# A change to a kernel

A Trainium2 kernel in Tile. Each change is traced through the code before it is run; then its result is given, and at the end why.

## The inputs

From the reference program:

~~~python
D_MODEL = 2048
BATCH = 1
SEQ = 256
DEPTH = 2
MIX_WIDTH = D_MODEL
DN_HEADS = 8
DN_HEAD_DIM = 128
DN_WIDTH = DN_HEADS * DN_HEAD_DIM
DN_CHUNK = 64
SHORT_CONV = 4
POOL_WINDOWS = (2, 4, 8, 16)
POOL_GROUPS = len(POOL_WINDOWS)
POOL_WIDTH = MIX_WIDTH - DN_WIDTH
POOL_GROUP_DIM = POOL_WIDTH // POOL_GROUPS
EVEN_IN = 4 * DN_WIDTH + 2 * DN_HEADS + POOL_WIDTH
CONF_WIDTH = D_MODEL
CONF_WIN = 31
D_FF = 4 * D_MODEL
N_EVEN = (DEPTH + 1) // 2
N_ODD = DEPTH // 2
EPS = 1e-6
kernel_name = 'hybrid_deltanet_pool_conformer_trunk'
_drawn_inputs = setup_inputs
def setup_inputs(seed: int = 0) -> dict:
    key = jax.random.key(seed)
    ks = jax.random.split(key, 24)
    f32 = jnp.float32
    def nrm(k, shape, fan_in):
        return jax.random.normal(k, shape, f32) * fan_in ** -0.5
    def gain(k, shape):
        return 1.0 + 0.05 * jax.random.normal(k, shape, f32)
    dt = jnp.exp(jax.random.uniform(ks[9], (N_EVEN, DN_HEADS), f32, math.log(1e-3), math.log(1e-1)))
    return {
        'x': jax.random.normal(ks[0], (BATCH, SEQ, D_MODEL), f32),
        'norm_mix_pre': gain(ks[1], (DEPTH, D_MODEL)),
        'norm_mix_post': gain(ks[2], (DEPTH, D_MODEL)),
        'norm_mlp_pre': gain(ks[3], (DEPTH, D_MODEL)),
        'norm_mlp_post': gain(ks[4], (DEPTH, D_MODEL)),
        'even_w_in': nrm(ks[5], (N_EVEN, D_MODEL, EVEN_IN), D_MODEL),
        'even_conv': nrm(ks[6], (N_EVEN, SHORT_CONV, 3 * DN_WIDTH), SHORT_CONV),
        'even_a_log': jnp.log(jax.random.uniform(ks[8], (N_EVEN, DN_HEADS), f32, 1.0, 16.0)),
        'even_dt_bias': dt + jnp.log(-jnp.expm1(-dt)),
        'even_dn_norm': gain(ks[10], (N_EVEN, DN_HEAD_DIM)),
        'even_pool_w': nrm(ks[11], (N_EVEN, POOL_GROUPS, POOL_GROUP_DIM, POOL_GROUP_DIM), POOL_GROUP_DIM),
        'even_pool_scale': gain(ks[12], (N_EVEN, POOL_WIDTH)),
        'even_w_out': nrm(ks[13], (N_EVEN, MIX_WIDTH, D_MODEL), MIX_WIDTH),
        'odd_w_in': nrm(ks[14], (N_ODD, D_MODEL, 2 * CONF_WIDTH), D_MODEL),
        'odd_dw': nrm(ks[15], (N_ODD, CONF_WIN, CONF_WIDTH), CONF_WIN),
        'odd_dw_b': 0.02 * jax.random.normal(ks[16], (N_ODD, CONF_WIDTH), f32),
        'odd_ln_g': gain(ks[17], (N_ODD, CONF_WIDTH)),
        'odd_ln_b': 0.02 * jax.random.normal(ks[18], (N_ODD, CONF_WIDTH), f32),
        'odd_w_out': nrm(ks[19], (N_ODD, CONF_WIDTH, D_MODEL), CONF_WIDTH),
        'mlp_w_up': nrm(ks[20], (DEPTH, D_MODEL, D_FF), D_MODEL),
        'mlp_w_down': nrm(ks[21], (DEPTH, D_FF, D_MODEL), D_FF),
    }
def setup_inputs(seed=0):
    import zlib
    import numpy as np
    out = dict(_drawn_inputs(seed))
    spreads = {}
    factors = {'odd_dw_b': 2.668, 'odd_ln_b': 5.446}
    for name, (base, spread) in spreads.items():
        noise = np.random.default_rng([zlib.crc32(name.encode()), seed]).standard_normal(out[name].shape)
        drawn = base * np.exp(spread * noise) if base else spread * noise
        out[name] = __import__('jax').numpy.asarray(drawn.astype(out[name].dtype))
    for name, factor in factors.items():
        out[name] = (out[name] * factor).astype(out[name].dtype)
    return out
~~~

## The kernel

This version passes the check below.

~~~python
from contextlib import ExitStack
import concourse.bass as bass
import concourse.tile as tile
from concourse import mybir
from concourse._compat import with_exitstack
F32 = mybir.dt.float32
F32R = mybir.dt.float32r
AF = mybir.ActivationFunctionType
ALU = mybir.AluOpType
PSUM = bass.MemoryType.PSUM
P = 128
SEQ = 256
D = 2048
KT = D // P
HEADS = 8
EPS = 1e-6
BIG = 1e30
WINDOWS = (2, 4, 8, 16)
LEVELS = (4, 8, 16, 32, 64)
V_MIX_PRE, V_MLP_PRE = 0, 32
V_CONV = 64
V_DNN = V_CONV + 96
V_PSC = V_DNN + 1
V_DW = V_PSC + 8
V_DWB = V_DW + 32 * KT
V_LNG = V_DWB + KT
V_LNB = V_LNG + KT
V_COLS = V_LNB + KT
ALL, HI, LO = slice(0, 2 * SEQ), slice(0, SEQ), slice(SEQ, 2 * SEQ)
PAD = 31
ROW = PAD + SEQ
@with_exitstack
def trunk_kernel(ctx: ExitStack, tc: tile.TileContext, x_in, xT, vec, posts, ab, cst, msk, inv,
                 ew, eba, epw, ewo, ow, owo, mu, md, out):
    nc = tc.nc
    cp = ctx.enter_context(tc.tile_pool(name="cp", bufs=1))
    wp = ctx.enter_context(tc.tile_pool(name="wp", bufs=3))
    sp = ctx.enter_context(tc.tile_pool(name="sp", bufs=2))
    pp = ctx.enter_context(tc.tile_pool(name="pp", bufs=4, space=PSUM))
    dp = ctx.enter_context(tc.tile_pool(name="dp", bufs=2, space=bass.MemoryType.DRAM))
    def operand_b():
        halves = [cp.tile([P, KT // 2, 2 * SEQ], F32R, tag=f"op_b{i}", name=f"op_b{i}") for i in range(2)]
        return lambda k, sl: halves[k // (KT // 2)][:, k % (KT // 2), sl]
    op_a_tile = cp.tile([P, KT, 2 * SEQ], F32R, name="op_a")
    def op_a(k, sl):
        return op_a_tile[:, k, sl]
    vecs = cp.tile([P, V_COLS], F32, name="vecs")
    csts = cp.tile([P, 6, P], F32, name="csts")
    abs_ = cp.tile([P, 16], F32, name="abs_")
    invs = cp.tile([P, 4, 16], F32, name="invs")
    msks = cp.tile([P, 9, P], mybir.dt.uint8, name="msks")
    ident, triu, ones, pos, neg, blk = (csts[:, i, :] for i in range(6))
    mhalf = cp.tile([P, 1], F32, name="mhalf")
    nc.gpsimd.memset(mhalf, -0.5)
    def big(shape, dt=F32):
        return cp.tile(shape, dt, tag="big", name="big")
    def v(col, n=1):
        return vecs[:, col:col + n]
    def sc(shape, tag, dt=F32, bufs=2, pool=sp):
        return pool.tile(shape, dt, tag=tag, name=tag, bufs=bufs)
    def bank(tag):
        return pp.tile([P, 2 * SEQ], F32, tag=tag, name=tag, bufs=4 if tag == "mm" else 2)
    def act(out_, in_, func=AF.Identity, scale=1.0, bias=0.0, **kw):
        return nc.scalar.activation(out_, in_, func, bias=bias, scale=scale, **kw)
    def stt(out_, a, s, b, op0=ALU.mult, op1=ALU.mult):
        return nc.vector.scalar_tensor_tensor(out_, a, s, b, op0=op0, op1=op1)
    def pin(ins):
        return tc.keep_in_program_order(ins)
    def mm(ps, lhsT, rhs, start=True, stop=True):
        nc.tensor.matmul(ps, lhsT, rhs, start=start, stop=stop)
    def pair(ap):
        return ap.rearrange("p (c t) -> p c t", c=2)
    def both(mask):
        return mask.unsqueeze(1).to_broadcast([P, 2, P])
    spare_pool, turn = [None], [0]
    def load(src, pinned=False):
        pool, extra = wp, {}
        turn[0] = (turn[0] + 1) % 4
        if turn[0] == 0 and spare_pool[0] is not None:
            pool, extra = spare_pool[0], {"bufs": 1}
        w = wp.tile([P, D], F32, tag="w", name="w", bufs=2)
        nc.sync.dma_start(w, src)
        wh = pool.tile([P, D], F32R, tag="wh", name="wh", **extra)
        wl = pool.tile([P, D], F32R, tag="wl", name="wl", **extra)
        ins = nc.scalar.copy(wh, w)
        if pinned:
            pin(ins)
        def low(pinned=False):
            ins = nc.vector.tensor_sub(wl, w, wh.bitcast(F32))
            if pinned:
                pin(ins)
            return wh, wl
        return low
    def weights(src):
        return load(src)() if isinstance(src, bass.AP) else src
    def merged(ps, wh, wl, op, n):
        for k in range(n):
            a = wh[:, k * P:(k + 1) * P]
            mm(ps, a, op(k, HI), start=k == 0, stop=False)
            mm(ps, a, op(k, LO), start=False, stop=False)
            mm(ps, wl[:, k * P:(k + 1) * P], op(k, HI), start=False, stop=k == n - 1)
    def gemm(src, op):
        wh, wl = weights(src)
        ps = bank("mm")
        merged(ps[:, :SEQ], wh, wl, op, KT)
        return ps[:, :SEQ]
    def gemm2(src, op):
        wh, wl = weights(src)
        ps = bank("mm")
        for k in range(KT):
            mm(ps, wh[:, k * P:(k + 1) * P], op(k, ALL), start=k == 0, stop=False)
            mm(ps[:, :SEQ], wl[:, k * P:(k + 1) * P], op(k, HI), start=False, stop=k == KT - 1)
        s = sc([P, SEQ], "hl")
        nc.scalar.copy(s, ps[:, SEQ:])
        return ps[:, :SEQ], s
    def gemm_t(srcs, op, order=(0, 1, 2, 3)):
        ps = [bank("mm"), bank("mm")]
        for q in order:
            wh, wl = weights(srcs[q])
            for kk in range(4):
                k = 4 * q + kk
                h, l = wh[:, 512 * kk:512 * kk + 512], wl[:, 512 * kk:512 * kk + 512]
                for c in range(2):
                    xh, xl = (op(k, slice(s + c * P, s + (c + 1) * P)) for s in (0, SEQ))
                    mm(ps[c], xh, h, start=k == 4 * order[0], stop=False)
                    mm(ps[c], xh, l, start=False, stop=False)
                    mm(ps[c], xl, h, start=False, stop=k == 4 * order[-1] + 3)
        return ps
    def split(op, k, src, scale=1.0):
        first = act(op(k, HI), src, scale=scale)
        hi = op(k, HI).bitcast(F32)
        if isinstance(scale, float):
            return first, nc.vector.tensor_sub(op(k, LO), src, hi)
        return first, stt(op(k, LO), src, scale, hi, op1=ALU.subtract)
    def rsqrt(dst, m):
        nc.gpsimd.tensor_tensor(dst, m, mhalf.to_broadcast(m.shape), op=ALU.pow)
        return dst
    def spread(col):
        ps = bank("sm")
        for c in range(2):
            mm(ps[:, c * P:(c + 1) * P], col[:, c:c + 1].to_broadcast([P, P]), ident)
        r = sc([P, SEQ], "rrow")
        nc.scalar.copy(r, ps[:, :SEQ])
        return r
    def channel_sums(acc):
        ps = bank("sm")
        for c in range(2):
            mm(ps[:, c * P:(c + 1) * P], acc[:, c * P:(c + 1) * P], ones)
        return pair(ps[:, :SEQ])[:, :, 0]
    def mean(src, scale, add):
        m = sc([P, 2], "mc", bufs=4)
        nc.vector.tensor_scalar(m, src, scale, add, op0=ALU.mult, op1=ALU.add)
        return m
    def square_into(acc, src, first, pool):
        if first:
            act(acc, src, AF.Square)
        else:
            s = sc([P, SEQ], "sq", pool=pool)
            act(s, src, AF.Square)
            nc.vector.tensor_add(acc, acc, s)
    def gains(i, pool):
        g = pool.tile([P, D], F32, tag="gains", name="gains", bufs=1)
        nc.sync.dma_start(g, posts[i:i + 1, :].to_broadcast([P, D]))
        return g
    def reload(src, pool):
        x = pool.tile([P, 2, D], F32, name="x")
        for c in range(2):
            nc.sync.dma_start(x[:, c, :], src[:, c, :])
        return x
    def post_norm(x, mix, rr, g_next=None, ahead=()):
        def update(lo, hi):
            for c in range(2):
                xs = x[:, c, lo * P:hi * P]
                pin(stt(xs, mix[:, c, lo * P:hi * P], rr[:, c:c + 1], xs, op1=ALU.add))
                if g_next is None:
                    nc.sync.dma_start(out[:, c, lo * P:hi * P], xs)
        def operand(lo, hi):
            for k in range(lo, hi):
                ps = bank(("sm", "ch")[k % 2])
                for c in range(2):
                    nc.tensor.transpose(ps[:, c * P:(c + 1) * P], x[:, c, k * P:(k + 1) * P], ident)
                for ins in split(op_a, k, ps[:, :SEQ], scale=v(g_next + k)):
                    pin(ins)
        if g_next is None:
            for b in range(4):
                update(4 * b, 4 * b + 4)
            return
        parts = ((0, 2), (2, 4), (4, 8), (8, 12), (12, 16))
        ready = [weights(src) for src in ahead[:-1]]
        last = load(ahead[-1], pinned=True)
        update(*parts[0])
        for i, part in enumerate(parts):
            if i + 1 < len(parts):
                update(*parts[i + 1])
            operand(*part)
            if i == 1:
                ready.append(last(pinned=True))
        return ready
    def rms(ss):
        s = sc([P, 2], "mc", bufs=4)
        pin(nc.vector.tensor_reduce(s, ss, axis=mybir.AxisListType.X, op=ALU.add))
        m = sc([P, 2], "mc", bufs=4)
        pin(nc.vector.tensor_scalar(m, s, 1.0 / D, EPS, op0=ALU.mult, op1=ALU.add))
        return rsqrt(sc([P, 2], "rc"), m)
    def mean_square(x, junk):
        ss = sc([P, 2], "mc", bufs=4)
        for c in range(2):
            pin(act(junk[:, c, :], x[:, c, :], AF.Square, accum_out=ss[:, c:c + 1]))
        return mean(ss, 1.0 / D, EPS)
    def project_out(src, op_b, g, order):
        mix = big([P, 2, D])
        ss = sc([P, 2, 4], "ss8")
        for b in range(4):
            ps = gemm_t(src[b], op_b, order)
            for c in range(2):
                j = sc([P, 512], "j5")
                act(j, ps[c], AF.Square, accum_out=ss[:, c, b:b + 1])
            for c in range(2):
                if b == 3 and c == 1:
                    rr = rms(ss)
                ins = nc.vector.tensor_mul(mix[:, c, 512 * b:512 * b + 512], ps[c], g[:, 512 * b:512 * b + 512])
                if b == 3:
                    pin(ins)
        return mix, rr
    def mlp(layer, r2, g, ready):
        mix = big([P, 2, D])
        ss = sc([P, 2, 4], "ss8")
        for piece in range(4):
            op_b = operand_b()
            for n in range(KT):
                hh, s = gemm2(ready.pop(0) if ready else mu[layer, piece * KT + n], op_a)
                h = sc([P, SEQ], "h")
                nc.vector.tensor_add(h, hh, s)
                f = sc([P, SEQ], "f")
                stt(f, h, 0.0, h, op0=ALU.max)
                split(op_b, n, f)
            for b in range(4):
                ps = gemm_t(md[layer, piece, b], op_b)
                for c in range(2):
                    m = mix[:, c, 512 * b:512 * b + 512]
                    if piece == 0:
                        nc.scalar.copy(m, ps[c])
                        continue
                    nc.vector.tensor_add(m, ps[c], m)
                    if piece == 3:
                        j = sc([P, 512], "j5")
                        act(j, m, AF.Square, scale=r2[:, c:c + 1], accum_out=ss[:, c, b:b + 1])
                if piece == 3:
                    for c in range(2):
                        m = mix[:, c, 512 * b:512 * b + 512]
                        if b == 3 and c == 1:
                            rr = rms(ss)
                        ins = stt(m, m, r2[:, c:c + 1], g[:, 512 * b:512 * b + 512])
                        if b == 3:
                            pin(ins)
        return mix, rr
    def first_operand(ep):
        acc = sc([P, SEQ], "acc", pool=ep, bufs=1)
        xqs = []
        for i in range(4):
            xq = sc([P, 4, SEQ], "xq", pool=ep, bufs=4)
            nc.sync.dma_start(xq, xT[:, 4 * i:4 * i + 4, :])
            xqs.append(xq)
        for k in range(KT):
            split(op_a, k, xqs[k // 4][:, k % 4, :], scale=v(V_MIX_PRE + k))
        for k in range(KT):
            square_into(acc, xqs[k // 4][:, k % 4, :], k == 0, ep)
        mraw = ep.tile([P, 9, P], F32, name="mraw", bufs=1)
        nc.gpsimd.dma_start(mraw, msk)
        nc.gpsimd.tensor_copy(msks, mraw)
        return spread(rsqrt(sc([P, 2], "rc"), mean(channel_sums(acc), 1.0 / D, EPS)))
    def gate_weights():
        w = wp.tile([P, D], F32, tag="w", name="w", bufs=2)
        nc.sync.dma_start(w[:, :KT * 16], eba)
        wv = w[:, :KT * 16].rearrange("p (k m) -> p k m", m=16)
        wh = wp.tile([P, D], F32R, tag="wh", name="wh")
        wl = wp.tile([P, D], F32R, tag="wl", name="wl")
        nc.vector.memset(wh.bitcast(F32), 0.0)
        nc.gpsimd.memset(wl.bitcast(F32), 0.0)
        whv = wh.rearrange("p (k m) -> p k m", m=P)[:, :, :16]
        nc.scalar.copy(whv, wv)
        nc.vector.tensor_sub(wl.rearrange("p (k m) -> p k m", m=P)[:, :, :16], wv, whv.bitcast(F32))
        return wh, wl
    def gates(r, wh, wl, ep):
        ps = bank("mm")
        merged(ps[:, :SEQ], wh, wl, op_a, KT)
        row = sc([16, SEQ], "t1", pool=ep)
        nc.vector.tensor_mul(row, ps[:16, :SEQ], r[:16, :])
        pt = bank("sm")
        for c in range(2):
            nc.tensor.transpose(pt[:, 16 * c:16 * c + 16], row[:, c * P:(c + 1) * P], ident[:16, :16])
        bt = sc([P, 2, 16], "bt", pool=ep, bufs=1)
        nc.vector.tensor_copy(bt, pt[:, :32].rearrange("p (c j) -> p c j", c=2))
        def small(tag):
            return sc([P, 2, HEADS], tag, pool=ep, bufs=1)
        al = sc([P, HEADS], "al", pool=ep, bufs=1)
        act(al, abs_[:, :HEADS], AF.Exp)
        beta, nbeta, g = small("beta"), small("nbeta"), small("g")
        act(beta, bt[:, :, :HEADS], AF.Exp, scale=-1.0)
        nc.vector.tensor_scalar_add(beta, beta, 1.0)
        nc.vector.reciprocal(beta, beta)
        nc.vector.tensor_scalar_mul(nbeta, beta, -1.0)
        a, e, z, z2, q = small("ga"), small("ge"), small("gz"), small("gz2"), small("gq")
        nc.vector.tensor_add(a, bt[:, :, HEADS:], abs_[:, HEADS:].unsqueeze(1).to_broadcast([P, 2, HEADS]))
        stt(e, a, -1.0, a, op1=ALU.max)
        act(e, e, AF.Exp, scale=-1.0)
        nc.vector.tensor_scalar_add(z, e, 2.0)
        nc.vector.reciprocal(z, z)
        nc.vector.tensor_mul(z, z, e)
        nc.vector.tensor_mul(z2, z, z)
        nc.vector.tensor_scalar_mul(q, z2, 1.0 / 17.0)
        for n in (15, 13, 11, 9, 7, 5, 3):
            stt(q, q, 1.0 / n, z2, op0=ALU.add)
        stt(q, q, 1.0, z, op0=ALU.add)
        nc.vector.tensor_scalar_max(a, a, 0.0)
        stt(a, q, 2.0, a, op1=ALU.add)
        stt(g, a, -1.0, al.unsqueeze(1).to_broadcast([P, 2, HEADS]))
        gf = g.rearrange("p c h -> p (c h)")
        ps = bank("sm")
        mm(ps[:, :16], triu, gf)
        mm(ps[:, 16:32], ones, gf)
        gc, ngc, eg, ek, be = small("gc"), small("ngc"), small("eg"), small("ek"), small("be")
        gcv = ps[:, :16].rearrange("p (c h) -> p c h", c=2)
        nc.vector.tensor_copy(gc, gcv)
        nc.vector.tensor_scalar_mul(ngc, gcv, -1.0)
        nc.vector.tensor_add(ek, ps[:, 16:32].rearrange("p (c h) -> p c h", c=2), ngc)
        act(eg, gc, AF.Exp)
        act(ek, ek, AF.Exp)
        nc.vector.tensor_mul(be, beta, eg)
        em = big([P, 2, HEADS, 2, P])
        for h in range(HEADS):
            ps = bank("sm")
            for c in range(2):
                mm(ps[:, c * P:(c + 1) * P], g[:, c, h:h + 1].to_broadcast([P, P]), triu)
            for i, mask in enumerate((pos, neg)):
                t = sc([P, 2, P], "t2", pool=ep, bufs=3)
                nc.vector.tensor_add(t, pair(ps[:, :SEQ]), both(mask))
                for c in range(2):
                    if i == 0:
                        act(em[:, 0, h, c, :], t[:, c, :], AF.Exp, scale=-1.0, bias=gc[:, c, h:h + 1])
                    else:
                        act(em[:, 1, h, c, :], t[:, c, :], AF.Exp, bias=ngc[:, c, h:h + 1])
        return em, beta, nbeta, eg, ek, be
    def conv4(n, r, ep):
        ps = gemm(ew[n], op_a)
        s = sc([P, SEQ], "t1", pool=ep)
        nc.vector.tensor_mul(s, ps, r)
        a = sc([P, SEQ], "t2", pool=ep, bufs=3)
        act(a, s, scale=v(V_CONV + 4 * n + 3))
        for d in (1, 2, 3):
            stt(a[:, d:], s[:, :SEQ - d], v(V_CONV + 4 * n + 3 - d), a[:, d:], op1=ALU.add)
        o = sc([P, SEQ], "kvq", pool=ep, bufs=6)
        act(o, a, AF.Silu)
        return o
    def flip(src):
        ps = bank("sm")
        for c in range(2):
            s = src[:, c, :] if len(src.shape) == 3 else src[:, c * P:(c + 1) * P]
            nc.tensor.transpose(ps[:, c * P:(c + 1) * P], s, ident)
        return pair(ps[:, :SEQ])
    def sumsq(src, ep, scale=None):
        ss = sc([P, 2], "ss")
        for c in range(2):
            j = sc([P, P], "jj", pool=ep, bufs=1)
            act(j, src[:, c, :], AF.Square, scale=1.0 if scale is None else scale[:, c:c + 1],
                accum_out=ss[:, c:c + 1])
        return ss
    def heads(h0, r, ep, scr, obs, em, beta, nbeta, eg, ek, be):
        def t3(tag, bufs=2):
            return sc([P, 2, P], tag, pool=ep, bufs=bufs)
        def t2(tag, bufs=1):
            return sc([P, P], tag, pool=ep, bufs=bufs)
        def quad(ap):
            return ap.rearrange("p (i t) -> p i t", i=4)
        def all4(mask):
            return mask.unsqueeze(1).to_broadcast([P, 4, P])
        kns, knTs = [], []
        a, aT, b, t = (scr[:, i] for i in range(4))
        spare = [scr[:, 6], scr[:, 7]]
        def keys():
            for h in (h0, h0 + 1):
                kT = conv4(HEADS + h, r, ep)
                kt = flip(kT)
                rk = rsqrt(sc([P, 2], "rk"), mean(sumsq(kt, ep), 1.0, EPS))
                kn, knT = t3("kn", 4), t3("knT", 4)
                for c in range(2):
                    act(kn[:, c, :], kt[:, c, :], scale=rk[:, c:c + 1])
                nc.scalar.copy(knT, flip(kn))
                kns.append(kn)
                knTs.append(knT)
        fronts = []
        def front():
            for hh in range(2):
                h, kn, knT = h0 + hh, kns[hh], knTs[hh]
                vt = flip(conv4(2 * HEADS + h, r, ep))
                vb = t3("vb", 4)
                for c in range(2):
                    act(vb[:, c, :], vt[:, c, :], scale=beta[:, c, h:h + 1])
                qT = conv4(h, r, ep)
                rq = rsqrt(sc([P, 2], "rq", bufs=4), mean(sumsq(flip(qT), ep), float(P), EPS * P))
                ps = bank("sm")
                at = t3("at", 4)
                for c in range(2):
                    mm(ps[:, c * P:(c + 1) * P], knT[:, c, :], qT[:, c * P:(c + 1) * P])
                nc.vector.tensor_mul(at, pair(ps[:, :SEQ]), em[:, 1, h, :, :])
                zp = gemm(ew[3 * HEADS + h], op_a)
                zs = sc([P, SEQ], "zs", pool=ep, bufs=4)
                nc.vector.tensor_mul(zs, zp, r)
                act(zs, zs, AF.Silu)
                fronts.append((vb, qT, rq, at, zs))
        def inverse(tT):
            ps = bank("ch")
            for i in range(4):
                knT = knTs[i // 2][:, i % 2, :]
                mm(ps[:, i * P:(i + 1) * P], knT, knT)
            for i in range(4):
                h, c = h0 + i // 2, i % 2
                stt(a[:, i, :], ps[:, i * P:(i + 1) * P], nbeta[:, c, h:h + 1], em[:, 0, h, c, :])
            ps = bank("ch")
            for i in range(4):
                nc.tensor.transpose(ps[:, i * P:(i + 1) * P], a[:, i, :], ident)
            nc.scalar.copy(aT, quad(ps))
            bT, xs = spare
            nc.vector.tensor_mul(b, a, all4(blk))
            nc.vector.tensor_mul(bT, aT, all4(blk))
            nc.vector.tensor_add(t, b, all4(ident))
            nc.vector.tensor_add(tT, bT, all4(ident))
            ps = bank("ch")
            for i in range(4):
                mm(ps[:, i * P:(i + 1) * P], b[:, i, :], bT[:, i, :])
            nc.scalar.copy(xs, quad(ps))
            pq, pr = bank("ch"), bank("ch")
            for i in range(4):
                mm(pq[:, i * P:(i + 1) * P], xs[:, i, :], t[:, i, :])
            for i in range(4):
                mm(pr[:, i * P:(i + 1) * P], t[:, i, :], xs[:, i, :])
            nc.vector.tensor_add(t, t, quad(pq))
            nc.vector.tensor_add(tT, tT, quad(pr))
            for lv in range(len(LEVELS)):
                last = lv == len(LEVELS) - 1
                px = bank("ch")
                xs = spare[lv % 2]
                for i in range(4):
                    mm(px[:, i * P:(i + 1) * P], aT[:, i, :], t[:, i, :])
                nc.scalar.copy(xs, quad(px))
                if not last:
                    pq = bank("ch")
                    for i in range(4):
                        mm(pq[:, i * P:(i + 1) * P], tT[:, i, :], xs[:, i, :])
                    nc.vector.copy_predicated(t, all4(msks[:, lv, :]), quad(pq))
                pr = bank("ch")
                for i in range(4):
                    mm(pr[:, i * P:(i + 1) * P], xs[:, i, :], tT[:, i, :])
                nc.vector.copy_predicated(tT, all4(msks[:, 4 + lv, :]), quad(pr))
        def finish(tT):
            for hh in range(2):
                h, kn = h0 + hh, kns[hh]
                vb, qT, rq, at, zs = fronts[hh]
                i0, i1 = 2 * hh, 2 * hh + 1
                kd, kb = t2("kd"), t2("kb")
                act(kd, kn[:, 0, :], scale=ek[:, 0, h:h + 1])
                act(kb, kn[:, 1, :], scale=be[:, 1, h:h + 1])
                vn, st, nw = t3("vn"), t2("st", 2), t2("nw", 2)
                ps = bank("sm")
                mm(ps[:, :P], tT[:, i0, :], vb[:, 0, :])
                mm(ps[:, P:2 * P], kb, tT[:, i1, :])
                nc.scalar.copy(vn[:, 0, :], ps[:, :P])
                act(nw, ps[:, P:2 * P], scale=-1.0)
                ps = bank("sm")
                mm(ps[:, :P], kd, vn[:, 0, :])
                nc.scalar.copy(st, ps[:, :P])
                ps = bank("sm")
                mm(ps[:, :P], tT[:, i1, :], vb[:, 1, :], stop=False)
                mm(ps[:, :P], nw, st, start=False)
                nc.scalar.copy(vn[:, 1, :], ps[:, :P])
                o = t3("o")
                ps = bank("sm")
                mm(ps[:, :P], at[:, 0, :], vn[:, 0, :])
                mm(ps[:, P:2 * P], qT[:, P:], st)
                mm(ps[:, 2 * P:3 * P], at[:, 1, :], vn[:, 1, :])
                nc.scalar.copy(o[:, 0, :], ps[:, :P])
                act(o[:, 1, :], ps[:, P:2 * P], scale=eg[:, 1, h:h + 1])
                nc.vector.tensor_add(o[:, 1, :], ps[:, 2 * P:3 * P], o[:, 1, :])
                ss = sumsq(o, ep, scale=rq)
                ro = rsqrt(sc([P, 2], "ro"), mean(ss, 1.0 / P, EPS))
                nc.vector.tensor_mul(ro, ro, rq)
                for c in range(2):
                    act(o[:, c, :], o[:, c, :], scale=ro[:, c:c + 1])
                oT = flip(o)
                y = sc([P, SEQ], "y", pool=ep)
                stt(pair(y), oT, v(V_DNN), pair(zs))
                split(obs, h, y)
        return keys, front, inverse, finish
    def pooling(r, ep, op_b):
        wh, wl = weights(epw)
        pool = big([P, 2 * len(WINDOWS), 2 * SEQ], F32R)
        for g, win in enumerate(WINDOWS):
            pl = lambda k, sl, g=g: pool[:, 2 * g + k, sl]
            for j in range(2):
                ps = gemm(ew[4 * HEADS + 2 * g + j], op_a)
                b = sc([P, 16 + SEQ], "t1", pool=ep)
                nc.gpsimd.memset(b[:, :16], 0.0)
                nc.vector.tensor_mul(b[:, 16:], ps, r)
                cur, d = b, 1
                while d < win:
                    nxt = sc([P, 16 + SEQ], "t2", pool=ep, bufs=3)
                    lo = 2 * d - 1
                    nc.vector.tensor_add(nxt[:, lo:], cur[:, lo:], cur[:, lo - d:16 + SEQ - d])
                    cur, d = nxt, 2 * d
                m = sc([P, SEQ], "zs", pool=ep, bufs=4)
                nc.vector.tensor_mul(m[:, :16], cur[:, 16:32], invs[:, g, :])
                nc.vector.tensor_sub(m[:, :16], m[:, :16], b[:, 16:32])
                stt(m[:, 16:], cur[:, 32:], 1.0 / win, b[:, 32:], op1=ALU.subtract)
                split(pl, j, m)
            for j in range(2):
                ps = bank("mm")
                a = [w[:, 512 * g:512 * g + 512].rearrange("p (k j m) -> p k j m", k=2, j=2)[:, :, j, :]
                     for w in (wh, wl)]
                for k in range(2):
                    mm(ps[:, :SEQ], a[0][:, k, :], pl(k, HI), start=k == 0, stop=False)
                    mm(ps[:, :SEQ], a[0][:, k, :], pl(k, LO), start=False, stop=False)
                    mm(ps[:, :SEQ], a[1][:, k, :], pl(k, HI), start=False, stop=k == 1)
                split(op_b, HEADS + 2 * g + j, ps[:, :SEQ], scale=v(V_PSC + 2 * g + j))
    def even():
        with tc.tile_pool(name="fp", bufs=2) as fp:
            wh, wl = gate_weights()
            r = first_operand(fp)
        with tc.tile_pool(name="ep", bufs=2) as ep:
            gs = gates(r, wh, wl, ep)
            scr = cp.tile([P, 8, 4, P], F32, tag="op_b1", name="scr")
            lower = cp.tile([P, KT // 2, 2 * SEQ], F32R, tag="op_b0", name="op_b0")
            rounds = [heads(h, r, ep, scr, lambda k, sl: lower[:, k, sl], *gs) for h in range(0, HEADS, 2)]
            rounds[0][0]()
            for i, (_, front, inverse, finish) in enumerate(rounds):
                front()
                if i + 1 < len(rounds):
                    rounds[i + 1][0]()
                with tc.high_priority():
                    inverse(scr[:, 4 + i % 2])
                    finish(scr[:, 4 + i % 2])
            upper = cp.tile([P, KT // 2, 2 * SEQ], F32R, tag="op_b1", name="op_b1")
            def op_b(k, sl):
                return (lower if k < KT // 2 else upper)[:, k % (KT // 2), sl]
            pooling(r, ep, op_b)
        return op_b
    def odd(r, ready):
        with tc.tile_pool(name="op", bufs=2) as op:
            ys = big([P, KT, SEQ])
            acs, acq = sc([P, SEQ], "acs", pool=op, bufs=1), sc([P, SEQ], "acq", pool=op, bufs=1)
            ky, sq = sc([P, SEQ], "ky", pool=op, bufs=1), sc([P, SEQ], "sq15", pool=op, bufs=1)
            warm = sc([P, 1], "warm", pool=op, bufs=1)
            taps = v(V_DW, 32 * KT).rearrange("p (n i) -> p n i", n=KT)
            def gated(n):
                ps = gemm(ready.pop(0) if ready else ow[KT + n], op_a)
                sg = sc([P, SEQ], "sg", pool=op)
                nc.vector.tensor_mul(sg, ps, r)
                act(sg, sg, AF.Sigmoid)
                nc.vector.tensor_mul(sg, sg, r)
                ps = gemm(ready.pop(0) if ready else ow[n], op_a)
                u = sc([P, ROW], "u", pool=op)
                nc.gpsimd.memset(u[:, :PAD], 0.0)
                nc.vector.tensor_mul(u[:, PAD:], ps, sg)
                ud = dp.tile([P, ROW], F32, tag="ud", name="ud")
                nc.sync.dma_start(ud, u)
                us = sc([P, 4, ROW], "us", pool=op, bufs=3)
                nc.sync.dma_start(us.rearrange("p g t -> p (g t)")[:, :4 * ROW - 3],
                                    bass.AP(tensor=ud.tensor, offset=ud.offset,
                                            ap=[[1, 4], [4 * ROW, 32], [1, 4 * ROW - 3]]))
                return us
            def convolved(n, us):
                wd = sc([P, 32, 32], "wd", pool=op)
                nc.vector.tensor_mul(wd, taps[:, n, :].unsqueeze(2).to_broadcast([P, 32, 32]),
                                     dia.unsqueeze(1).to_broadcast([P, 32, 32]))
                ps = bank("sm")
                for i in range(8):
                    for g in range(4):
                        nc.tensor.matmul(ps[32 * g:32 * g + 32, :SEQ], wd[:, 8 * g + i, :],
                                         us[:, g, PAD - 3 - 4 * i:PAD - 3 - 4 * i + SEQ],
                                         start=i == 0, stop=i == 7, tile_position=(0, 32 * g))
                a = ys[:, n, :]
                bias = v(V_DWB + n)
                if n == 0:
                    act(a, ps[:, :SEQ], bias=bias)
                    pk = bank("sm")
                    mm(pk[:, :SEQ], ones, a)
                    act(ky, pk[:, :SEQ], scale=1.0 / P)
                    nc.vector.tensor_sub(a, a, ky)
                    nc.vector.tensor_copy(acs, a)
                    act(acq, a, AF.Square)
                    return
                stt(a, ps[:, :SEQ], bias, ky, op0=ALU.add, op1=ALU.subtract)
                s = sq if n == KT - 1 else sc([P, SEQ], "sq", pool=op)
                act(s, a, AF.Square)
                if n < KT - 1:
                    nc.vector.tensor_add(acs, acs, a)
                    nc.vector.tensor_add(acq, acq, s)
            def totals(acc, last):
                ps = bank("ch")
                for c in range(2):
                    t = slice(c * P, (c + 1) * P)
                    mm(ps[:, t], acc[:, t], ones, stop=False)
                    mm(ps[:, t], last[:, t], ones, start=False)
                return pair(ps[:, :SEQ])[:, :, 0]
            lag = []
            for n in range(KT):
                lag.append((n, gated(n)))
                if len(lag) == 3:
                    convolved(*lag.pop(0))
            pin(act(warm, mhalf, AF.Silu))
            while lag:
                convolved(*lag.pop(0))
            last = ys[:, KT - 1, :]
            mc, vc = sc([P, 2], "mc", bufs=4), sc([P, 2], "mc", bufs=4)
            pin(nc.vector.tensor_scalar(mc, totals(acs, last), 1.0 / D, 0.0, op0=ALU.mult, op1=ALU.add))
            pin(nc.vector.tensor_scalar(vc, totals(acq, sq), 1.0 / D, EPS, op0=ALU.mult, op1=ALU.add))
            m2 = sc([P, 2], "rk")
            pin(nc.vector.tensor_mul(m2, mc, mc))
            pin(nc.vector.tensor_sub(vc, vc, m2))
            rc = rsqrt(sc([P, 2], "rc"), vc)
            mr = sc([P, 2], "rk")
            pin(nc.vector.tensor_mul(mr, mc, rc))
            rows = bank("sm")
            for i, col in enumerate((rc, mr)):
                for c in range(2):
                    mm(rows[:, i * SEQ + c * P:i * SEQ + (c + 1) * P], col[:, c:c + 1].to_broadcast([P, P]), ident)
            op_b = operand_b()
            def scaled(n):
                a = ys[:, n, :]
                pin(nc.vector.tensor_mul(a, a, rows[:, :SEQ]))
                pin(nc.vector.tensor_sub(a, a, rows[:, SEQ:]))
                pin(act(a, a, AF.Silu, scale=v(V_LNG + n), bias=v(V_LNB + n)))
            scaled(0)
            for n in range(KT):
                if n + 1 < KT:
                    scaled(n + 1)
                for ins in split(op_b, n, ys[:, n, :]):
                    pin(ins)
        return op_b
    nc.gpsimd.dma_start(vecs, vec)
    nc.gpsimd.dma_start(csts, cst)
    nc.gpsimd.dma_start(abs_, ab)
    nc.gpsimd.dma_start(invs, inv)
    dia = cp.tile([P, 32], F32, name="dia")
    nc.vector.tensor_add(dia, ident[:, :32], ident[:, 32:64])
    nc.vector.tensor_add(dia, dia, ident[:, 64:96])
    nc.vector.tensor_add(dia, dia, ident[:, 96:])
    xd = dp.tile([P, 2, D], F32, name="xd", bufs=1)
    r = ready = None
    for layer in range(2):
        if layer == 0:
            op_b = even()
        else:
            op_b = odd(r, ready)
        with tc.tile_pool(name="xp", bufs=1) as xp:
            spare_pool[0], turn[0] = xp, 0
            g = gains(2 * layer, xp)
            x = reload(x_in if layer == 0 else xd, xp)
            mix, rr = project_out(ewo if layer == 0 else owo, op_b, g, (2, 3, 0, 1) if layer == 0 else (0, 1, 2, 3))
            ready = post_norm(x, mix, rr, V_MLP_PRE + KT * layer, [mu[layer, n] for n in range(4)])
            r2 = mean_square(x, mix)
            nc.vector.reciprocal(r2, r2)
            g = gains(2 * layer + 1, xp)
            mix, rr = mlp(layer, r2, g, ready)
            if layer == 0:
                ready = post_norm(x, mix, rr, V_MIX_PRE + KT, [ow[KT], ow[0], ow[KT + 1]])
                r = spread(rsqrt(sc([P, 2], "rc"), mean_square(x, mix)))
                nc.gpsimd.dma_start(xd, x)
            else:
                post_norm(x, mix, rr)
            spare_pool[0] = None
def kernel(**inputs):
    import numpy as np
    import concourse.bacc as bacc
    from concourse.bass_utils import run_bass_kernel_spmd
    a = {k: np.asarray(val) for k, val in inputs.items()}
    def tiled(w):
        k, n = w.shape
        return w.reshape(k // P, P, n // P, P).transpose(2, 1, 0, 3).reshape(n // P, P, k)
    def col(w):
        return w.reshape(-1, P).T
    dw = np.concatenate([a["odd_dw"][0][::-1], np.zeros((1, D), np.float32)])
    dw = dw.reshape(8, 4, KT, 4, 32)[:, ::-1].transpose(1, 4, 2, 3, 0).reshape(P, KT * 32)
    vec = np.concatenate(
        [col(a["norm_mix_pre"]), col(a["norm_mlp_pre"]),
         a["even_conv"][0].reshape(4, 24, P).transpose(2, 1, 0).reshape(P, 96),
         a["even_dn_norm"][0][:, None], col(a["even_pool_scale"][0]), dw,
         col(a["odd_dw_b"][0]), col(a["odd_ln_g"][0]), col(a["odd_ln_b"][0])], axis=1)
    posts = np.stack([a[n][i] for i in range(2) for n in ("norm_mix_post", "norm_mlp_post")])
    ab = np.broadcast_to(np.concatenate([a["even_a_log"][0], a["even_dt_bias"][0]]), (P, 16))
    i, j = np.arange(P)[:, None], np.arange(P)[None, :]
    cst = np.stack([i == j, i <= j, np.ones((P, P)), BIG * (i <= j), -BIG * (j < i), i // 4 == j // 4],
                   axis=1).astype(np.float32)
    low = [(i // (2 * s) == j // (2 * s)) & (i % (2 * s) >= s) & (j % (2 * s) < s) for s in LEVELS]
    msk = np.stack(low[:4] + [m.T for m in low], axis=1).astype(np.float32)
    inv = np.stack([1.0 / np.minimum(np.arange(1, 17), w) for w in WINDOWS]).astype(np.float32)
    inv = np.broadcast_to(inv, (P, 4, 16))
    w_in = a["even_w_in"][0]
    eba = w_in[:, 4096:4112].reshape(KT, P, 16).transpose(1, 0, 2).reshape(P, KT * 16)
    w_in = np.concatenate([w_in[:, :4096], w_in[:, 4112:]], axis=1)
    epw = a["even_pool_w"][0].reshape(4, 2, P, 256).transpose(2, 0, 1, 3).reshape(P, D)
    w_odd = a["odd_w_in"][0].reshape(D, 2 * KT, 4, 32).transpose(0, 1, 3, 2).reshape(D, 2 * D)
    def blocks(w):
        return w.reshape(4, 4, P, 4, 512).transpose(3, 0, 2, 1, 4).reshape(4, 4, P, D)
    x = a["x"][0]
    arrays = {
        "x_in": x.reshape(2, P, D).transpose(1, 0, 2),
        "xT": x.T.reshape(KT, P, SEQ).transpose(1, 0, 2),
        "vec": vec, "posts": posts, "ab": ab, "cst": cst, "msk": msk, "inv": inv,
        "ew": tiled(w_in), "eba": eba, "epw": epw, "ewo": blocks(a["even_w_out"][0]),
        "ow": tiled(w_odd), "owo": blocks(a["odd_w_out"][0]),
        "mu": np.stack([tiled(w) for w in a["mlp_w_up"]]),
        "md": np.stack([np.stack([blocks(w[p * D:(p + 1) * D]) for p in range(4)]) for w in a["mlp_w_down"]]),
    }
    arrays = {k: np.ascontiguousarray(val) for k, val in arrays.items()}
    nc = bacc.Bacc("TRN2", target_bir_lowering=False, num_devices=1)
    args = [nc.dram_tensor(k, val.shape, mybir.dt.from_np(val.dtype), kind="ExternalInput").ap()
            for k, val in arrays.items()]
    args.append(nc.dram_tensor("out_0_dram", (P, 2, D), F32, kind="ExternalOutput").ap())
    with tile.TileContext(nc, schedule_with_timeline_sim=True) as tc:
        trunk_kernel(tc, *args)
    r = run_bass_kernel_spmd(nc, [arrays], core_ids=[0])
    got = r.results[0]["out_0_dram"]
    return np.ascontiguousarray(got.transpose(1, 0, 2)).reshape(1, SEQ, D)
~~~

## The check

Each version is built for the chip and then run in the instruction-level simulator with its race detector on. The run must end, and the outputs must be finite and agree with the reference within bounds. A version can fail by a data race, a semaphore race, a deadlock, NaN or inf, wrong values, a read of memory that it has not written, or a refusal by the build. The simulator fills memory that was never written with NaN and refuses most reads of bytes that still belong to an earlier tile. Tile gives a tile its slot at its first write; tiles of one tag take their slots in the order in which the code first writes them, while other ready work may be reordered; a deadlock over slots is found when the kernel is built.

## Change 1, to the kernel above

~~~diff
--- before.py
+++ after.py
@@ -17,18 +17,21 @@
 BIG = 1e30
 WINDOWS = (2, 4, 8, 16)
 LEVELS = (4, 8, 16, 32, 64)
+NEAR, GROUPS = 11, 5
 V_MIX_PRE, V_MLP_PRE = 0, 32
 V_CONV = 64
 V_DNN = V_CONV + 96
 V_PSC = V_DNN + 1
 V_DW = V_PSC + 8
-V_DWB = V_DW + 32 * KT
+V_NEAR = V_DW + 4 * GROUPS * KT
+V_DWB = V_NEAR + NEAR * KT
 V_LNG = V_DWB + KT
 V_LNB = V_LNG + KT
 V_COLS = V_LNB + KT
 ALL, HI, LO = slice(0, 2 * SEQ), slice(0, SEQ), slice(SEQ, 2 * SEQ)
 PAD = 31
 ROW = PAD + SEQ
+FAR = ROW - 3 - NEAR
 @with_exitstack
 def trunk_kernel(ctx: ExitStack, tc: tile.TileContext, x_in, xT, vec, posts, ab, cst, msk, inv,
                  ew, eba, epw, ewo, ow, owo, mu, md, out):
@@ -549,7 +552,7 @@
             acs, acq = sc([P, SEQ], "acs", pool=op, bufs=1), sc([P, SEQ], "acq", pool=op, bufs=1)
             ky, sq = sc([P, SEQ], "ky", pool=op, bufs=1), sc([P, SEQ], "sq15", pool=op, bufs=1)
             warm = sc([P, 1], "warm", pool=op, bufs=1)
-            taps = v(V_DW, 32 * KT).rearrange("p (n i) -> p n i", n=KT)
+            taps = v(V_DW, 4 * GROUPS * KT).rearrange("p (n i) -> p n i", n=KT)
             def gated(n):
                 ps = gemm(ready.pop(0) if ready else ow[KT + n], op_a)
                 sg = sc([P, SEQ], "sg", pool=op)
@@ -563,24 +566,34 @@
                 ud = dp.tile([P, ROW], F32, tag="ud", name="ud")
                 nc.sync.dma_start(ud, u)
                 us = sc([P, 4, ROW], "us", pool=op, bufs=3)
-                nc.sync.dma_start(us.rearrange("p g t -> p (g t)")[:, :4 * ROW - 3],
-                                    bass.AP(tensor=ud.tensor, offset=ud.offset,
-                                            ap=[[1, 4], [4 * ROW, 32], [1, 4 * ROW - 3]]))
-                return us
-            def convolved(n, us):
-                wd = sc([P, 32, 32], "wd", pool=op)
-                nc.vector.tensor_mul(wd, taps[:, n, :].unsqueeze(2).to_broadcast([P, 32, 32]),
-                                     dia.unsqueeze(1).to_broadcast([P, 32, 32]))
+                for g in range(4):
+                    nc.sync.dma_start(us[:, g, :FAR],
+                                      bass.AP(tensor=ud.tensor, offset=ud.offset + 32 * g * ROW,
+                                              ap=[[1, 4], [ROW, 32], [1, FAR]]))
+                w = v(V_NEAR + n * NEAR, NEAR)
+                acc = sc([P, SEQ], "near", pool=op, bufs=4)
+                if n == 0:
+                    act(acc, u[:, PAD:], scale=w[:, :1])
+                else:
+                    stt(acc, u[:, PAD:], w[:, :1], ky, op1=ALU.subtract)
+                for d in range(1, NEAR):
+                    stt(acc, u[:, PAD - d:PAD - d + SEQ], w[:, d:d + 1], acc, op1=ALU.add)
+                return us, acc
+            def convolved(n, us, near):
+                wd = sc([P, 4 * GROUPS, 32], "wd", pool=op)
+                nc.vector.tensor_mul(wd, taps[:, n, :].unsqueeze(2).to_broadcast([P, 4 * GROUPS, 32]),
+                                     dia.unsqueeze(1).to_broadcast([P, 4 * GROUPS, 32]))
                 ps = bank("sm")
-                for i in range(8):
+                for i in range(GROUPS):
+                    lo = PAD - 3 - NEAR - 4 * i
                     for g in range(4):
-                        nc.tensor.matmul(ps[32 * g:32 * g + 32, :SEQ], wd[:, 8 * g + i, :],
-                                         us[:, g, PAD - 3 - 4 * i:PAD - 3 - 4 * i + SEQ],
-                                         start=i == 0, stop=i == 7, tile_position=(0, 32 * g))
+                        nc.tensor.matmul(ps[32 * g:32 * g + 32, :SEQ], wd[:, GROUPS * g + i, :],
+                                         us[:, g, lo:lo + SEQ],
+                                         start=i == 0, stop=i == GROUPS - 1, tile_position=(0, 32 * g))
                 a = ys[:, n, :]
                 bias = v(V_DWB + n)
                 if n == 0:
-                    act(a, ps[:, :SEQ], bias=bias)
+                    stt(a, ps[:, :SEQ], bias, near, op0=ALU.add, op1=ALU.add)
                     pk = bank("sm")
                     mm(pk[:, :SEQ], ones, a)
                     act(ky, pk[:, :SEQ], scale=1.0 / P)
@@ -588,7 +601,7 @@
                     nc.vector.tensor_copy(acs, a)
                     act(acq, a, AF.Square)
                     return
-                stt(a, ps[:, :SEQ], bias, ky, op0=ALU.add, op1=ALU.subtract)
+                stt(a, ps[:, :SEQ], bias, near, op0=ALU.add, op1=ALU.add)
                 s = sq if n == KT - 1 else sc([P, SEQ], "sq", pool=op)
                 act(s, a, AF.Square)
                 if n < KT - 1:
@@ -603,7 +616,7 @@
                 return pair(ps[:, :SEQ])[:, :, 0]
             lag = []
             for n in range(KT):
-                lag.append((n, gated(n)))
+                lag.append((n, *gated(n)))
                 if len(lag) == 3:
                     convolved(*lag.pop(0))
             pin(act(warm, mhalf, AF.Silu))
@@ -678,12 +691,13 @@
         return w.reshape(k // P, P, n // P, P).transpose(2, 1, 0, 3).reshape(n // P, P, k)
     def col(w):
         return w.reshape(-1, P).T
-    dw = np.concatenate([a["odd_dw"][0][::-1], np.zeros((1, D), np.float32)])
-    dw = dw.reshape(8, 4, KT, 4, 32)[:, ::-1].transpose(1, 4, 2, 3, 0).reshape(P, KT * 32)
+    dw = a["odd_dw"][0][::-1]
+    near = dw[:NEAR].reshape(NEAR, KT, P).transpose(2, 1, 0).reshape(P, KT * NEAR)
+    dw = dw[NEAR:].reshape(GROUPS, 4, KT, 4, 32)[:, ::-1].transpose(1, 4, 2, 3, 0).reshape(P, KT * 4 * GROUPS)
     vec = np.concatenate(
         [col(a["norm_mix_pre"]), col(a["norm_mlp_pre"]),
          a["even_conv"][0].reshape(4, 24, P).transpose(2, 1, 0).reshape(P, 96),
-         a["even_dn_norm"][0][:, None], col(a["even_pool_scale"][0]), dw,
+         a["even_dn_norm"][0][:, None], col(a["even_pool_scale"][0]), dw, near,
          col(a["odd_dw_b"][0]), col(a["odd_ln_g"][0]), col(a["odd_ln_b"][0])], axis=1)
     posts = np.stack([a[n][i] for i in range(2) for n in ("norm_mix_post", "norm_mlp_post")])
     ab = np.broadcast_to(np.concatenate([a["even_a_log"][0], a["even_dt_bias"][0]]), (P, 16))
@@ -698,7 +712,6 @@
     eba = w_in[:, 4096:4112].reshape(KT, P, 16).transpose(1, 0, 2).reshape(P, KT * 16)
     w_in = np.concatenate([w_in[:, :4096], w_in[:, 4112:]], axis=1)
     epw = a["even_pool_w"][0].reshape(4, 2, P, 256).transpose(2, 0, 1, 3).reshape(P, D)
-    w_odd = a["odd_w_in"][0].reshape(D, 2 * KT, 4, 32).transpose(0, 1, 3, 2).reshape(D, 2 * D)
     def blocks(w):
         return w.reshape(4, 4, P, 4, 512).transpose(3, 0, 2, 1, 4).reshape(4, 4, P, D)
     x = a["x"][0]
@@ -707,7 +720,7 @@
         "xT": x.T.reshape(KT, P, SEQ).transpose(1, 0, 2),
         "vec": vec, "posts": posts, "ab": ab, "cst": cst, "msk": msk, "inv": inv,
         "ew": tiled(w_in), "eba": eba, "epw": epw, "ewo": blocks(a["even_w_out"][0]),
-        "ow": tiled(w_odd), "owo": blocks(a["odd_w_out"][0]),
+        "ow": tiled(a["odd_w_in"][0]), "owo": blocks(a["odd_w_out"][0]),
         "mu": np.stack([tiled(w) for w in a["mlp_w_up"]]),
         "md": np.stack([np.stack([blocks(w[p * D:(p + 1) * D]) for p in range(4)]) for w in a["mlp_w_down"]]),
     }
~~~

### Trace

1. Hunks in order.
- Constants: `NEAR, GROUPS = 11, 5`; `V_DW` block shrinks, `V_NEAR` is added, `FAR = ROW - 3 - NEAR`.
- `taps` view: 4·5·16 columns of `vecs`.
- `gated`: one load of `us` becomes four loads of `us[:, g, :FAR]`. A new SBUF tag "near" (pool `op`, bufs=4) gets 11 vector or scalar steps reading `u`, `V_NEAR` columns and `ky`. It returns a pair.
- `convolved`: takes `near`; `wd` becomes [128, 20, 32]; 5 trips of 4 matmuls into an "sm" bank; the n == 0 `act` becomes `stt`; for n > 0 the `stt` adds `near` in place of subtracting `ky`.
- `lag` tuple: three members.
- Host: `dw` split into `near` and far taps, `vec` gains `near`, and `w_odd` is dropped in favour of `a["odd_w_in"][0]`.

2. Do the `vecs` columns agree between host and device? Far taps take 4·5·16 = 320 columns and near taps 11·16 = 176, together 496 against 512 before. The host concatenates `dw, near, col(a["odd_dw_b"][0])`, in the order of `V_DW`, `V_NEAR`, `V_DWB`. `V_COLS` follows the same sum, so the `vecs` load matches in shape.

3. Does dropping `w_odd` put channels on the right partitions? Previously the columns of a tile were permuted so that partition 4j+i held channel 32i+j, and the single load used `[4 * ROW, 32]`. Now partition p of `u` holds channel p. The new source for group g starts at `32 * g * ROW` with `[[1, 4], [ROW, 32], [1, FAR]]`. Partition 32a+b of `us[:, g, :]` therefore gets channel 32g+b shifted by a, the same contents as before. Element counts are 4·32·273 on the source and 128·273 on the destination. The far end is 272 + 3 = 275, below ROW = 287, so no row runs into the next. The destination steps partitions through dim 0 only, which is what the Trainium skill's DMA page requires.

4. Are unwritten bytes of `us` read? Columns 273 to 286 of each group are never written. `lo = PAD - 3 - NEAR - 4 * i` gives 17, 13, 9, 5, 1 for i = 0..4. The largest read ends at 17 + 256 = 273 = FAR and the smallest starts at 1. All reads lie in written columns.

5. Are the tap delays right? For trip i and shift a, the source time is t − 14 − 4i + a, a delay of 11 + 4i + (3 − a). The host takes `dw[NEAR:]`, 31 − 11 = 20 rows, reshapes to (5, 4, 16, 4, 32) and reverses the second axis, so index a holds delay 11 + 4i + 3 − a. The transpose (1, 4, 2, 3, 0) puts a and channel on partitions and n, g, i on columns. `wd[:, GROUPS * g + i, :]` reads column 5g+i. For i = 0, a = 3 the delay is 11; for i = 4, a = 0 it is 30. Near taps cover d = 0..10 with column n·11 + d, reading `u[:, PAD - d:PAD - d + SEQ]`; the lowest start is 21, inside the zeroed pad. Delays 0 to 30 are each covered once.

6. Matmul group and operand rules. Each of the four column strips has start at i == 0 and stop at i == 4, with outputs in different quadrants of one "sm" bank; zero regions on trn2 go by quadrant, as the Trainium skill's PSUM page states. The row tile is 0 for every one. `stt(a, ps[:, :SEQ], bias, near, ...)` has one PSUM tensor and one SBUF tensor, within the limit of one PSUM tensor input for VectorE.

7. Slots of "near" and "u". At most three `near` tiles are pending, and a fourth may be allocated; bufs=4 holds them. `u` has two slots, its last readers being the accumulate steps inside the same `gated(n)`, so nothing later keeps it. Space: "near" adds 4·1024 = 4096 bytes, `wd` loses 2·(4096 − 2560) = 3072, `vecs` loses 64; a growth of 960 bytes per partition.

8. Who writes `ky` before its first read? This read has moved. Before the change, `ky` was read only in `convolved(n)` for n ≥ 1, by `stt(a, ps[:, :SEQ], bias, ky, op0=ALU.add, op1=ALU.subtract)`. Its only writer is `act(ky, pk[:, :SEQ], scale=1.0 / P)` in `convolved(0)`, and `convolved(0)` came before `convolved(1)`. Now the read is in `gated`: `stt(acc, u[:, PAD:], w[:, :1], ky, op1=ALU.subtract)` for n ≠ 0.

9. The loop by hand.
- n = 0: `gated(0)` takes the `act` branch and does not read `ky`; `lag` has length 1, so nothing is convolved.
- n = 1: `gated(1)` takes the else branch and reads `ky`; `lag` has length 2, again nothing is convolved.
- n = 2: `gated(2)` reads `ky`; then `lag` reaches length 3 and `convolved(0)` runs, writing `ky` for the first time.
- n = 3: `gated(3)` reads a written `ky`; then `convolved(1)` uses the near tile made in trip 1.
- n = 15: `gated(15)` reads the written `ky`.
So two reads, in trips 1 and 2, precede the only write in program order.

10. Could anything supply those bytes earlier, or move the read later? `ky` is created by `sc([P, SEQ], "ky", pool=op, bufs=1)`, which writes nothing, and no memset names it. Dependencies come from the order in which the code traces accesses, so the `stt` of trip 1 has no earlier writer to wait on; the later `act` would instead be ordered after those reads. Since a tile gets its slot at its first write, `ky` has no proper contents at that read. The pool `op` opens where earlier pools lived, so the bytes are either never-written NaN or another tile's. No schedule gives trip 1 the mean.

11. Weighing. Layout, taps, bounds and slots close. The fault is certain on every schedule: `gated(1)` and `gated(2)` read `ky` before `convolved(0)` writes it. The first effect is a read of a tile not yet written; NaN in `near` would only be its consequence. The forecast is a failure by reading unwritten memory.

Verdict before the run: it reads memory that it has not written, or goes out of bounds (chance of passing: 3 in 100).

### Result

The version read memory that it had not written, or went out of bounds.

~~~text
RuntimeError: Attempt to read data for sbuf tensor ky_10012 (id: 1204) accessed memory that's potentially conflicting with
  - gains_4874 (line 165, id: 602)
~~~

## Trying a fix

Steps 8 to 10 found this fault. `ky_10012` is the `ky` that `gated(1)` reads first; `gains_4874` is the `gains` tile of closed pool `xp`, whose old bytes lie there. Trips 1 and 2 must postpone their subtraction until `convolved`, because every channel needs the same shift.

~~~diff
--- before.py
+++ after.py
@@ -573,5 +573,5 @@
                 w = v(V_NEAR + n * NEAR, NEAR)
                 acc = sc([P, SEQ], "near", pool=op, bufs=4)
-                if n == 0:
+                if n < 3:
                     act(acc, u[:, PAD:], scale=w[:, :1])
                 else:
@@ -603,4 +603,6 @@
                     return
                 stt(a, ps[:, :SEQ], bias, near, op0=ALU.add, op1=ALU.add)
+                if n < 3:
+                    nc.vector.tensor_sub(a, a, ky)
                 s = sq if n == KT - 1 else sc([P, SEQ], "sq", pool=op)
                 act(s, a, AF.Square)
~~~

`gated(0)` to `gated(2)` no longer name `ky`. `convolved(1)` and `convolved(2)` subtract it after `convolved(0)` wrote it, and `gated(3)` onward read it written, so each block is shifted exactly once. No tile is added and four `near` slots still cover the lag. What remains is a second fault hidden behind the first, in the four loads or the tap layout; the trace found none, so passing is likely. Chance of passing: 91 in 100.

The patched version passed the check.

The pass confirms that the first write of `ky` now precedes all its reads; it does not prove the patch on a chip, where it was not run. The patch cures the fault and keeps the near taps in `gated`, at the price of one extra `tensor_sub` for n = 1 and n = 2. "must postpone" is too strong: calling `convolved(0)` before `gated(1)` would also supply the value, at the loss of lag there.

## Why change 1 failed

A value may be read only after the call that writes it, in the order in which the code makes its calls; the rule comes from that order and from the check's refusal of bytes of an earlier tile. Before the change every read of `ky` stood in `convolved`, behind the write. By the code a chip would be harmed too: channel tiles 1 and 2 would have stale bytes subtracted in place of the mean (not run).

The trace in hindsight. The forecast was right, and by the real cause. Steps 8 and 9 decided it. Step 10 left open whether the bytes were "never-written NaN or another tile's"; the message points to another tile's, `gains_4874`. The recounts hold: 320 + 176 = 496 columns, FAR = 287 − 3 − 11 = 273, `lo` from 17 to 1, growth 4096 − 3072 − 64 = 960 bytes. The layout, tap and bounds steps are consistent with the pass of the patched version, which keeps those lines. One detail of step 8 is false: before the change `ky` was not read only for n ≥ 1, since `convolved(0)` also reads it, after its write, in `nc.vector.tensor_sub(a, a, ky)`; the forecast does not rest on that.

To carry over. When a read of a value made once in a loop is moved to an earlier stage of a lagged loop, run the first trips by hand and check that the writer's call still comes before each moved read.
